# A change to a kernel

A Trainium2 kernel in raw Bass. Each change is traced through the code before it is run; then its result is given, and at the end why.

## The inputs

From the reference program:

~~~python
D_MODEL = 1024
BATCH = 1
SEQ = 1024
DEPTH = 2
CHUNK = 64
HEAD_DIM = 64
N_MIXERS = 2
SWA_Q_HEADS = 16
SWA_KV_HEADS = 4
SWA_WINDOW = 128
SWA_WIN_CHUNKS = SWA_WINDOW // CHUNK
FOX_HEADS = 16
FOX_QBLOCK = 128
D_FF = -(-8 * D_MODEL // (3 * 256)) * 256
ROPE_THETA = 10000.0
RMS_EPS = 1e-6
NEG_INF = -1e30
N_A_LAYERS = (DEPTH + 1) // 2
N_B_LAYERS = DEPTH // 2
kernel_name = "hybrid_swa_sink_fox_trunk"
_drawn_inputs = setup_inputs
def setup_inputs(seed: int = 0) -> dict:
    key = jax.random.key(seed)
    ks = jax.random.split(key, 16)
    f32 = jnp.float32
    D = D_MODEL
    swa_in_w = (SWA_Q_HEADS + 2 * SWA_KV_HEADS) * HEAD_DIM
    fox_in_w = 3 * FOX_HEADS * HEAD_DIM + FOX_HEADS
    x = jax.random.normal(ks[0], (BATCH, SEQ, D), f32)
    norm_mix = 1.0 + 0.05 * jax.random.normal(ks[1], (DEPTH, D), f32)
    norm_ffn = 1.0 + 0.05 * jax.random.normal(ks[2], (DEPTH, D), f32)
    swa_w_in = jax.random.normal(ks[3], (N_A_LAYERS, D, swa_in_w), f32) * D ** -0.5
    swa_sinks = jax.random.normal(ks[4], (N_A_LAYERS, SWA_Q_HEADS), f32)
    swa_w_out = jax.random.normal(ks[5], (N_A_LAYERS, SWA_Q_HEADS * HEAD_DIM, D), f32) * (SWA_Q_HEADS * HEAD_DIM) ** -0.5
    fox_w_in = jax.random.normal(ks[6], (N_B_LAYERS, D, fox_in_w), f32) * D ** -0.5
    fox_f_bias = (jnp.linspace(1.0, 6.0, FOX_HEADS, dtype=f32)[None, :]
                  + 0.1 * jax.random.normal(ks[7], (N_B_LAYERS, FOX_HEADS), f32))
    fox_w_out = jax.random.normal(ks[8], (N_B_LAYERS, FOX_HEADS * HEAD_DIM, D), f32) * (FOX_HEADS * HEAD_DIM) ** -0.5
    ffn_w_gate_up = jax.random.normal(ks[9], (DEPTH, D, 2 * D_FF), f32) * D ** -0.5
    ffn_w_down = jax.random.normal(ks[10], (DEPTH, D_FF, D), f32) * D_FF ** -0.5
    norm_final = 1.0 + 0.05 * jax.random.normal(ks[11], (D,), f32)
    return {"x": x, "norm_mix": norm_mix, "norm_ffn": norm_ffn,
            "swa_w_in": swa_w_in, "swa_sinks": swa_sinks, "swa_w_out": swa_w_out,
            "fox_w_in": fox_w_in, "fox_f_bias": fox_f_bias, "fox_w_out": fox_w_out,
            "ffn_w_gate_up": ffn_w_gate_up, "ffn_w_down": ffn_w_down,
            "norm_final": norm_final}
def setup_inputs(seed=0):
    import zlib
    import numpy as np
    out = dict(_drawn_inputs(seed))
    spreads = {}
    factors = {'swa_sinks': 8.0}
    for name, (base, spread) in spreads.items():
        noise = np.random.default_rng([zlib.crc32(name.encode()), seed]).standard_normal(out[name].shape)
        drawn = base * np.exp(spread * noise) if base else spread * noise
        out[name] = __import__('jax').numpy.asarray(drawn.astype(out[name].dtype))
    for name, factor in factors.items():
        out[name] = (out[name] * factor).astype(out[name].dtype)
    return out
~~~

## The kernel

This version passes the check below. Parts that the changes do not touch are left out, as marked.

~~~python
import numpy as np
from contextlib import ExitStack
import concourse.bass as bass
from concourse import mybir
FP32 = mybir.dt.float32
F32R = mybir.dt.float32r
BF16 = mybir.dt.bfloat16
ALU = mybir.AluOpType
ACT = mybir.ActivationFunctionType
AX = mybir.AxisListType
P = 128
SEQ = 1024
D = 1024
KD = D // P
TT = SEQ // P
HALF = SEQ // 2
HD = 64
CHUNK = 64
SWA_Q, SWA_KV = 16, 4
GQ = SWA_Q // SWA_KV
FOX_H = 16
D_FF = 2816
FT = D_FF // P
DG = 2
DSTEPS = 7 * DG
DP = 4 * DSTEPS
D_REST = FT - KD * DG
# ... lines 28 to 34 stand in the diff
def trunk(nc, x, norm_mix, norm_ffn, swa_w_in, swa_sinks, swa_w_out, fox_w_in, fox_f_bias, fox_w_out,
          w_gate_up, w_down, norm_final, rope, masks, out):
    ctx = ExitStack()
    with ctx:
        base = (nc.sbuf_base + 63) // 64 * 64
        def at(name, kib, shape, dt=FP32):
            return nc.alloc_sbuf_tensor_at(name, shape, dt, offset=base + int(kib * 1024))
        x_t = at("x_t", 0, [P, KD, SEQ])
        fox_p = [[at(f"fox_p{e}{g}", (6 * e, 12 + 8 * e)[g], [P, (6, TT)[g], 2 * P]) for g in range(2)] for e in range(2)]
        swa_p = [at(f"swa_p{i}", 32 + 2 * i, [P, HALF]) for i in range(2)]
        h_hi = at("h_hi", 32, [P, KD, SEQ], F32R)
        h_lo = at("h_lo", 64, [P, KD, SEQ], F32R)
        x_fin = at("x_fin", 32, [P, KD, SEQ])
        score = [at(f"score{i}", (32, 36, 40, 44, 88, 92)[i], [P, SEQ]) for i in range(6)]
        swa_score = [at(f"swa_score{i}", 40 + 2 * i, [P, HALF]) for i in range(4)]
        swa_own = [at(f"swa_own{i}", (136, 48)[i], [P, TT, P]) for i in range(2)]
        swa_crossed = [at(f"swa_crossed{i}", 52 + 4 * i, [P, TT, P]) for i in range(2)]
        fox_loads = [[[at(f"fox_{w}{e}_{n}", k, [P, SEQ], F32R) for w, k in zip(("q_hi", "q_lo", "k"), ks)]
                      for e, ks in enumerate(heads)] + [at(f"fox_v_{n}", kv, [P, TT, P]) if kv else None]
# ... lines 54 to 74 left out
        work_c = at("work_c", 180, [P, SEQ])
# ... lines 76 to 124 left out
        f_bias = small("f_bias", [FOX_H, 1])
        nat_v = small("nat_v", [P, TT])
        nat_y = small("nat_y", [P, TT])
        nat_t = small("nat_t", [P, TT])
        neg_max = [small(f"neg_max{i}", [P, GQ]) for i in range(6)]
        psum_l = [small(f"psum_l{i}", [P, GQ]) for i in range(6)]
        sink_e = [small(f"sink_e{i}", [P, GQ]) for i in range(4)]
        inv_l = [small(f"inv_l{i}", [P, GQ]) for i in range(6)]
        eps_c = small("eps_c", [P, 1])
# ... lines 134 to 139 stand in the diff
        wf_both = at("wf_both", 184 + 0.5, [P, KD, 3 * FOX_H], F32R)
        wf_hi, wf_lo = wf_both[:, :, 0:FOX_H], wf_both[:, :, 2 * FOX_H:3 * FOX_H]
        causal = at("causal", 192, [P, P])
        psum = nc.alloc_psum_tensor("psum", [P, 8 * HALF], FP32)
        bank = [psum[:, i * HALF:(i + 1) * HALF] for i in range(8)]
        x_scr = nc.dram_tensor("x_scr", [P, KD, SEQ], FP32).ap()
        fox_qk = [nc.dram_tensor(f"fox_qk_{w}", [2 * FOX_H * HD, SEQ], FP32).ap() for w in ("hi", "lo")]
        fox_v = nc.dram_tensor("fox_v", [FOX_H // 2 * P, TT, P], FP32).ap()
        hid_scr = nc.dram_tensor("hid_scr", [P, FT, SEQ], FP32).ap()
        t_scr = nc.dram_tensor("t_scr", [P, KH * DG, 4 * HALF], FP32).ap()
        cum_scr = nc.dram_tensor("cum_scr", [FOX_H, SEQ], FP32).ap()
        def sem(name):
            return ctx.enter_context(nc.semaphore(name))
# ... lines 153 to 155 left out
        mm_done = sem("mm_done")
        evac_done = sem("evac_done")
# ... lines 158 to 163 left out
        xin_loaded = [sem(f"xin_loaded{i}") for i in range(TT)]
# ... lines 165 to 168 left out
        h_ready = sem("h_ready")
# ... lines 170 to 177 left out
        rstd_ready = sem("rstd_ready")
        swapped = sem("swapped")
        cos_done = sem("cos_done")
        sin_done = sem("sin_done")
        c_ready = sem("c_ready")
        part_high = sem("part_high")
# ... lines 184 to 189 stand in the diff
        gate_mm = sem("gate_mm")
        gate_v = sem("gate_v")
        gate_a = sem("gate_a")
        gate_stored = sem("gate_stored")
# ... lines 194 to 227 left out
        x_stored = sem("x_stored")
# ... lines 229 to 233 left out
        C_O0 = C_A0 + SWA_IN
        C_F0 = C_O0 + 2 * KD
        C_A1 = C_F0 + KD
        C_O1 = C_A1 + FOX_IN
        C_F1 = C_O1 + 2 * KD
        C_END = C_F1 + KD
        def wait(eng, s, value):
            if not (isinstance(value, int) and value <= 0):
                eng.wait_ge(s, value)
# ... lines 243 to 268 left out
        def a_block(q, i):
            if i in S_OF:
                return a_sum[S_OF[i]][:, :, :]
            strip, k0 = {0: (0, 0), 1: (0, KH), 6: (1, KH)}[i]
# ... lines 273 to 293 left out
        def out_bank(t):
            b = (0, 2, 6)[t % 3]
            return psum[:, b * HALF:b * HALF + D]
        def half(h):
            return slice(h * HALF, (h + 1) * HALF)
        def apart(eng):
            eng.nop(nofuse=True)
        block = ctx.enter_context(nc.Block())
        class Attention:
# ... lines 303 to 315 stand in the diff
                self.p_act, self.p_dve = sem(f"{name}_p_act"), sem(f"{name}_p_dve")
                self.pv_done = sem(f"{name}_pv_done")
                self.oh_done = sem(f"{name}_oh_done")
                self.o_free = sem(f"{name}_o_free")
                self.tiles = [(0, 1), (2, 3), (4,), (5,), (6,), (7,)] if self.fox else [(t,) for t in range(TT)]
# ... lines 321 to 324 left out
                self.blocks = [[[(0, 0, 1), (1, 0, 2)]], [[(2, 0, 3)], [(3, 0, 4)]]] + \
                    [[[(t, 0, 4)], [(t, 4, t - 3)]] for t in range(4, TT)] if self.fox else [[0]] * TT
                self.fills = [len(b) for b in self.blocks]
                self.unit_fills = sum(self.fills)
                self.groups = TT // 2 if self.fox else TT
# ... lines 330 to 353 left out
        swa, fox = Attention("swa"), Attention("fox")
# ... lines 355 to 410 left out
        w_in_view = {"swa": swa_w_in[0].rearrange("(k p) n -> p k n", p=P),
# ... lines 412 to 419 left out
        def _(sp):
            def load_w(c, p, src, n=KD, into=w_raw):
                wait(sp, w_split, c - 1)
                sp.dma_start(into[p][:, 0:n, :], src).then_inc(w_loaded[p], 16)
            def strip(view, m):
                return view[:, :, bass.ds(m * P, P)]
            def load_out_w(c0, view, j):
                load_w(c0 + j, j % 2, strip(view, j % KD))
            def load_out(c0, view, layer):
                sp.wait_ge(mm_done, 2 * (c0 + 1))
# ... lines 430 to 433 left out
            def load_heads(a, u, b):
                wait(sp, a.max_done, 2 * a.steps * (u - 1))
                for e in range(2):
                    q_hi, q_lo, k = fox_operands(u, b)[e]
                    for r in range(2):
                        sp.dma_start(q_hi[rows(r), :].bitcast(FP32), fox_qk[0][bass.ds((2 * u + e) * HD, HD), :])\
                            .then_inc(a.qk_in[b], 16)
                        sp.dma_start(k[rows(r), :].bitcast(FP32), fox_qk[r][bass.ds((FOX_H + 2 * u + e) * HD, HD), :])\
                            .then_inc(a.qk_in[b], 16)
                        sp.dma_start(q_lo[rows(r), :].bitcast(FP32), fox_qk[1][bass.ds((2 * u + e) * HD, HD), :])\
                            .then_inc(a.qk_in[b], 16)
            def load_cum(a, u):
                for e in range(2):
                    wait(sp, a.max_done, a.count(u - 1, e, a.steps - 1) + 1)
                    sp.dma_start(fox_cum(u, e)[:, :], cum_scr[bass.ds(2 * u + e, 1), :].to_broadcast([P, SEQ]))\
                        .then_inc(cum_in[e], 16)
            def load_v(a, u, b):
                wait(sp, a.pv_done, a.groups * (u - 1))
                sp.dma_start(fox_v_of(b)[:, :, :], fox_v[bass.ds(u * P, P), :, :]).then_inc(a.v_in[b], 16)
            def swap_halves(c):
                sp.wait_ge(evac_done, 2 * c + 2)
                wait(sp, c_ready, c)
# ... lines 456 to 462 left out
            def cross_values(i):
                sp.wait_ge(value_high, 2 * (i + 1))
                sp.dma_start(swa_crossed[i][rows(0), 1:TT, :], swa_own[i][rows(0), 1:TT, :]).then_inc(v_crossed[i], 16)
                sp.dma_start(swa_crossed[i][rows(1), 1:TT, :], swa_own[i][rows(1), 0:TT - 1, :]).then_inc(v_crossed[i], 16)
            def load_pair(a, u, b):
                load_heads(a, u, b)
                load_v(a, u, b)
                load_cum(a, u)
            def load_a(layer, j, q):
                r = FT * layer + j
                wait(sp, a_low, NP * (r - 1))
                sp.dma_start(a_raw[q][:, 0, :, :], strip(gu_view[layer], j)).then_inc(a_loaded[q], 16)
                sp.dma_start(a_raw[q][:, 1, :, :], strip(gu_view[layer], FT + j)).then_inc(a_loaded[q], 16)
            def store_hid(layer, j, q):
                sp.wait_ge(hid_done, 2 * (FT * layer + j + 1))
                sp.dma_start(hid_scr[:, bass.ds(j, 1), :], hid_out[q][:, :].unsqueeze(1)).then_inc(hid_stored[q], 16)
# ... lines 479 to 498 left out
            def load_down(layer, c0, stored_x):
# ... lines 500 to 530 left out
                sp.wait_ge(x_stored, stored_x)
# ... lines 532 to 565 left out
                        load_d(0)
                        load_d(1)
                        load_set(3)
                sp.wait_ge(d_prod, base + 48)
                load_set(4)
# ... lines 571 to 589 stand in the diff
                else:
                    for i in range(2):
                        cross_values(i)
                k = 2 if a.fox else 0
                for j in range(2, 4):
                    load_out_w(C_O1 if a.fox else C_O0, w_out_view[a.name], j)
# ... lines 596 to 605 left out
            for t in range(TT):
# ... lines 607 to 617 left out
            for r in range(2):
                sp.dma_start(sinks[rows(r), :], swa_sinks.rearrange("a (n r) -> r a n", r=2)[r].to_broadcast([HD, SWA_Q // 2]),
                             allow_slow_non_contiguous=True).then_inc(const_in, 16)
            load_w(2, 0, strip(w_in_view["swa"], 2))
            for c in range(SWA_IN - SWA_V):
                if c + 3 < SWA_IN:
                    load_w(c + 3, (c + 3) % 2, strip(w_in_view["swa"], c + 3))
# ... lines 625 to 627 left out
            sp.wait_ge(x_stored, 16)
            for j in range(2):
                load_out_w(C_O0, w_out_view["swa"], j)
            attention_loads(swa)
            load_out(C_O0, w_out_view["swa"], 0)
            load_ffn(0, C_F0, 16 * (KD + 1))
            for p in range(2):
                load_w(C_A1 + p, p, strip(w_in_view["fox"], p), into=dw_raw)
            sp.wait_ge(w_split, C_A1 + 2)
# ... lines 637 to 647 stand in the diff
            for t in range(0, TT, 2):
                sp.wait_ge(out_ready[0], t // 2 + 1)
                sp.dma_start(out_view[t], out_tile[t][:, :]).then_inc(out_stored[0], 16)
            for p in range(2):
                sp.wait_ge(out_stored[p], 16 * TT // 2)
        @block.gpsimd
        def _(pool):
# ... lines 655 to 682 left out
            def weight_sums(r, q):
# ... lines 684 to 686 left out
                for n, (dst, in0, in1, op) in enumerate(((0, a10, a11, ALU.add), (1, a00, a10, ALU.subtract),
                                                         (2, a_sum[0][:, :, :], a00, ALU.subtract),
                                                         (3, a01, a_sum[2][:, :, :], ALU.subtract))):
                    wait(pool, a_low, NP * (r - 1) + 3 + n)
                    wait(pool, a_summed, 4 * r + n)
# ... lines 692 to 728 left out
            def sum_squares_out(g):
                used = SQ_USED[g]
                for j in range(2 * KD):
# ... lines 732 to 735 left out
                    wait(pool, sq_used, used)
# ... lines 737 to 757 left out
            def rope_cosine(c):
                pool.wait_ge(evac_done, 2 * c + 2)
                wait(pool, c_ready, c)
# ... lines 761 to 785 left out
        def _(act):
            def high(c, p):
                if isinstance(c, int) and c < SWA_IN:
                    act.wait_ge(w_scaled, c + 1)
                else:
                    act.wait_ge(w_loaded[p], 8 * (c - p) + 16)
                wait(act, mm_done, 2 * c - 2)
                nc.scalar.activation(w_hi[p][:, :, :], w_raw[p][:, :, :], ACT.Copy).then_inc(w_high, 1)
            def d_high(c, p, n=D_REST):
                act.wait_ge(w_loaded[p], 8 * (c - p) + 16)
                wait(act, mm_done, 2 * c - 2)
                nc.scalar.activation(dw_hi[p][:, 0:n, :], dw_raw[p][:, 0:n, :], ACT.Copy).then_inc(w_high, 1)
            def norm_root(k, part=None):
                if k == 0:
                    act.wait_ge(start_sum, TT)
# ... lines 801 to 803 left out
                nc.scalar.activation(nat_y[:, c], norm_ssq(k)[:, c], ACT.Sqrt, bias=eps_c[:, :], scale=1.0 / D)\
                    .then_inc(sd_done, 1)
            def norm_spread(k, part=None):
                rstd = rstd_ffn if k % 2 else rstd_lin
                for h in range(2) if part is None else (part,):
                    act.wait_ge(bc_done, 2 * k + h + 1)
                    nc.scalar.activation(rstd[:, half(h)], bank[6 + h], ACT.Copy).then_inc(rstd_ready, 1)
            def part_high_of(p, before, scale, s, value):
                act.wait_ge(s, value)
                wait(act, stored[p], 16 * (before - p))
                nc.scalar.activation(part_hi[p][:, :], work_c[:, :], ACT.Copy, scale=scale).then_inc(part_high, 1)
            def value_copy(p, n, into, before=None):
                if before is not None:
                    act.wait_ge(stored[p], before)
                for h in range(2):
                    act.wait_ge(part_t, 2 * n + h + 1)
                    nc.scalar.activation(into[p][:, half(h)], bank[4 + h], ACT.Copy).then_inc(value_high, 1)
            def store_part(p, before, dst, m):
# ... lines 822 to 831 stand in the diff
                act.wait_ge(a.max_done, n + 1)
                if a.fox:
                    for i, t in enumerate(a.tiles[s]):
                        sc = score[sl][:, fox_at(t):fox_at(t) + fox_w(t)]
                        last = nc.scalar.activation(sc, sc, ACT.Exp, bias=neg_max[sl][:, i:i + 1], scale=-1.0,
# ... lines 837 to 839 left out
                for b in range(4):
                    at0 = slice(b * P, (b + 1) * P)
                    nc.scalar.activation(swa_score[sl][:, at0], bank[s % 4][:, at0], ACT.Exp,
                                         bias=neg_max[sl][:, b:b + 1], scale=-SCALE,
                                         accum_out=psum_l[sl][:, b:b + 1] if b < 1 else None)
                nc.scalar.activation(sink_e[sl][:, :], sink_e[sl][:, :], ACT.Exp).then_inc(a.exp_done, 1)
            def probs_high(a, u, e, s):
# ... lines 847 to 850 left out
                wait(act, a.pv_done, a.groups * u + g - 1)
# ... lines 852 to 858 left out
                else:
                    nc.scalar.activation(swa_p[par][:, :], tb, ACT.Copy).then_inc(a.p_act, 1)
            def result_high(a, u, e, s):
                g = a.group(s)
                act.wait_ge(a.pv_done, a.groups * u + g + 1)
                if a.fox:
                    apart(act)
                    nc.scalar.activation(o_hi[g // 2][:, bass.ds(u, 1), g % 2 * 2 * P:(g % 2 + 1) * 2 * P],
                                         bank[O_BANK][:, 0:2 * P].unsqueeze(1), ACT.Copy).then_inc(a.oh_done, 1)
                else:
                    nc.scalar.activation(swa_out(o_hi, u, s), swa_result(), ACT.Copy).then_inc(a.oh_done, 1)
# ... lines 870 to 893 left out
            def update_out(c0, g, layer):
                k, r0 = g + 1, FT * layer
                for j in range(2 * KD):
# ... lines 897 to 899 left out
                    act.wait_ge(evac_done, 2 * (c0 + j) + 2)
# ... lines 901 to 905 left out
                    if h:
                        act.dma_start(x_scr[:, m, :], x_t[:, m, :]).then_inc(x_stored, 16)
# ... lines 908 to 917 left out
            def update_ffn(c0, k, c_next=None):
                def pair(i, ahead):
                    for p in range(2):
                        c, m = c0 + 2 * i + p, 2 * i + p
                        for h in range(2):
                            act.wait_ge(evac_done, 2 * c + h + 1)
                            apart(act)
                            dst = (h_hi if c_next else x_fin)[:, bass.ds(m, 1), half(h)]
                            nc.scalar.activation(dst, x_t[:, bass.ds(m, 1), half(h)], ACT.Copy,
                                                 scale=gains[:, k + 1, bass.ds(m, 1)]).then_inc(hi_done, 1)
                            squares(m, k, h)
                        if c_next:
                            act.dma_start(x_scr[:, bass.ds(m, 1), :], x_t[:, bass.ds(m, 1), :]).then_inc(x_stored, 16)
# ... lines 931 to 937 left out
            def weight_high(r, q, i):
# ... lines 939 to 942 left out
                wait(act, *prod_at(r - 1, i))
                nc.scalar.activation(a_hi[i][:, :, :], a_block(q, i), ACT.Copy).then_inc(a_high, 1)
            def block_high(layer, i):
# ... lines 946 to 950 left out
                nc.scalar.activation(b_hi[i][:, :, :], src[:, :, :], ACT.Copy).then_inc(b_high, 1)
            def set_part_high(layer, k):
                act.wait_ge(set_in[k], 16 * (layer + 1))
                nc.scalar.activation(set_hi[k][:, :], set_full[k][:, :], ACT.Copy).then_inc(set_high, 1)
            def down_weight_high(layer, c):
# ... lines 956 to 966 left out
                nc.scalar.activation(a_hi[c % NP][:, :, :], d_operand(g, i, w), ACT.Copy).then_inc(d_ahigh, 1)
            def down_block_high(layer, n):
                act.wait_ge(d_block_in[n % 4], d_loads(layer, n))
                nc.scalar.activation(b_hi[D_SLOT[n]][:, :, :], d_full[D_SLOT[n]][:, :, :], ACT.Copy).then_inc(d_bhigh, 1)
# ... lines 971 to 981 left out
            def products_act(r, q, first=False, last=False, layer=0, c0=0):
                bk = lambda i: prod_bank(q, i)
                act.wait_ge(*prod_at(r, 0))
                wait(act, c_done, 4 * r - 3)
                nc.scalar.activation(p1_keep[:, :], bk(0), ACT.Copy).then_inc(p1_kept, 1)
# ... lines 987 to 992 left out
                wait(act, p57_kept, r)
                nc.scalar.activation(p5_keep[:, :], bk(2), ACT.Copy).then_inc(p5_kept, 1)
# ... lines 995 to 1003 left out
                wait(act, c_done, 4 * r)
                nc.scalar.activation(u2_keep[:, :], bk(4), ACT.Copy).then_inc(u2_kept, 1)
# ... lines 1006 to 1036 left out
            for t in range(TT):
                ps, here = start_ps(t), (slice(None), slice(None), slice(t * P, (t + 1) * P))
                act.wait_ge(xin_t, t + 1)
                nc.scalar.activation(h_hi[here], ps, ACT.Copy)
                nc.scalar.activation(x_t[here], ps, ACT.Copy).then_inc(start_copy, 1)
# ... lines 1042 to 1044 left out
            act.wait_ge(start_copy, TT)
            act.dma_start(x_scr[:, :, :], x_t[:, :, :]).then_inc(x_stored, 16)
# ... lines 1047 to 1056 left out
            act.wait_ge(x_stored, 16)
# ... lines 1058 to 1064 left out
            nc.scalar.activation(wf_hi, wf_raw[:, :, :], ACT.Copy).then_inc(gate_w, 1)
            def fox_in_pair(i, scale, first=False):
                for p in range(2):
                    m = 2 * i + p
                    c = C_A1 + m
                    high(c + 2, p)
                    if not (first and p == 0):
                        store_part(1 - p, m - 1, fox_qk, m - 1)
                    part_high_of(p, m, scale, evac_done, 2 * c + 2)
            fox_in_pair(0, -1.0, True)
            act.wait_ge(gate_v, 6)
            nc.scalar.activation(gate[3][:, :], gate[2][:, :], ACT.Exp).then_inc(gate_a, 1)
            act.wait_ge(gate_v, 7)
            nc.scalar.activation(gate[5][:, :], gate[4][:, :], ACT.Ln).then_inc(gate_a, 1)
            with act.Fori(1, 4) as i:
# ... lines 1080 to 1102 stand in the diff
            update_ffn(C_F1, 3)
            norm_root(4)
            act.wait_ge(newton, NEWTON_STEPS * 7)
            for t in range(1, TT, 2):
                act.wait_ge(out_t, t + 1)
                nc.scalar.activation(out_tile[t][:, :], out_bank(t), ACT.Copy, scale=nat_y[:, t:t + 1])\
# ... lines 1109 to 1112 left out
        def _(dve):
            V = nc.vector
            def low(c, p):
                dve.wait_ge(w_high, c + 1)
                V.tensor_tensor(w_lo[p][:, :, :], w_raw[p][:, :, :], w_hi[p][:, :, :].bitcast(FP32), ALU.subtract)\
                    .then_inc(w_split, 1)
# ... lines 1119 to 1138 left out
            def norm_diag(k, part=None):
# ... lines 1140 to 1142 left out
                V.tensor_tensor(diag[:, c, :], ident[:, :].unsqueeze(1).to_broadcast([P, n, P]),
                                nat_y[:, c].unsqueeze(2).to_broadcast([P, n, P]), ALU.mult).then_inc(diag_done, 1)
            def scale_half(c, h, dst, src):
                dve.wait_ge(mm_done, 2 * c + h + 1)
                V.tensor_tensor(dst[:, half(h)], src, rstd_lin[:, half(h)], ALU.mult).then_inc(evac_done, 1)
            def part_low_of(p, n, scale):
                dve.wait_ge(part_high, n + 1)
# ... lines 1150 to 1160 stand in the diff
                ps = psum[:, e * SEQ:(e + 1) * SEQ]
                dve.wait_ge(a.qk_done, n + 1)
                if a.fox:
                    if s == 0:
                        dve.wait_ge(cum_in[e], 16 * u + 16)
                    apart(dve)
                    for i, t in enumerate(a.tiles[s]):
                        here = slice(fox_at(t), fox_at(t) + fox_w(t))
                        last = V.tensor_tensor_reduce(out=score[sl][:, here], in0=ps[:, here],
                                                      in1=fox_cum(u, e)[:, 0:fox_w(t)],
                                                      scale=SCALE, scalar=3.0e38, op0=ALU.add, op1=ALU.min,
# ... lines 1172 to 1174 left out
                V.tensor_reduce(neg_max[sl][:, :], bank[s % 4].rearrange("p (b w) -> p b w", b=4), AX.X, ALU.min)\
# ... lines 1176 to 1184 left out
            def inverse(a, u, e, s):
# ... lines 1186 to 1191 left out
                else:
                    V.tensor_reduce(psum_l[sl][:, 1:4], swa_score[sl][:, P:4 * P].rearrange("p (b w) -> p b w", b=3),
                                    AX.X, ALU.add).then_inc(a.rows_done, 1)
                    dve.wait_ge(a.rows_done, n + 1)
                    V.tensor_tensor(psum_l[sl][:, :], psum_l[sl][:, :], sink_e[sl][:, :], ALU.add)\
                        .then_inc(a.sum_done, 1)
                    dve.wait_ge(a.sum_done, n + 1)
                    V.reciprocal(inv_l[sl][:, :], psum_l[sl][:, :]).then_inc(a.inv_done, 1)
            def probs_copy(a, u, e, s):
                g = a.group(s)
                if a.fox and s:
                    wait(dve, a.pv_done, a.groups * u + g - 1)
# ... lines 1204 to 1207 left out
                if not a.fox and s % 2:
                    wait(dve, a.pv_done, a.groups * u + g - 1)
                    dve.wait_ge(a.t_done, a.fill(u, e, s) + 1)
                    V.tensor_copy(swa_p[g % 2][:, :], a.bank_of(e, s, 0)[0]).then_inc(a.p_dve, 1)
            def result_low(a, u, e, s):
                g = a.group(s)
                dve.wait_ge(a.oh_done, a.groups * u + g + 1)
                if a.fox:
                    at0 = (slice(None), bass.ds(u, 1), slice(g % 2 * 2 * P, (g % 2 + 1) * 2 * P))
                    V.tensor_tensor(o_lo[g // 2][at0], bank[O_BANK][:, 0:2 * P].unsqueeze(1), o_hi[g // 2][at0].bitcast(FP32),
                                    ALU.subtract).then_inc(a.o_free, 1)
# ... lines 1219 to 1248 left out
            def add_strip(c, m, p):
                for h in range(2):
                    dve.wait_ge(mm_done, 2 * c + h + 1)
                    xs = x_t[:, bass.ds(m, 1), half(h)]
                    V.tensor_tensor(xs, bank[2 * p + h].unsqueeze(1), xs, ALU.add).then_inc(evac_done, 1)
            def update_out(c0, layer, back, k):
                for j in range(2 * KD):
# ... lines 1256 to 1260 left out
                    dve.wait_ge(mm_done, 2 * (c0 + j) + 2)
                    V.tensor_tensor(x_t[:, m, half(h)], bank[j % 4], x_t[:, m, half(h)], ALU.add).then_inc(evac_done, 2)
# ... lines 1263 to 1268 left out
                    if j == KD + 3:
                        dve.wait_ge(rstd_ready, 2 * k + 1)
# ... lines 1271 to 1277 left out
            def update_ffn(c0, c_next=None):
                def low_part(k):
                    for h in range(2):
                        dve.wait_ge(hi_done, 2 * k + h + 1)
                        V.scalar_tensor_tensor(out=h_lo[:, k, half(h)], in0=x_t[:, k, half(h)],
                                               scalar=gains[:, 2, k:k + 1], in1=h_hi[:, k, half(h)].bitcast(FP32),
                                               op0=ALU.mult, op1=ALU.subtract).then_inc(h_ready, 1)
# ... lines 1285 to 1307 left out
            def blocks_dve(layer, k):
                n0, t0 = 4 * layer, 4 * layer
                def mixed(dst, in0, in1):
                    V.tensor_tensor(dst[:, :, :], in0[:, :, :], in1[:, :, :], ALU.subtract).then_inc(t_dve, 1)
                dve.wait_ge(rstd_ready, 2 * k + 2)
# ... lines 1313 to 1331 left out
            def hidden_mixed(layer, r, i):
                n, (even, odd) = 4 * (KH * DG * layer + i), hid_out
                dve.wait_ge(hid_done, 2 * (r + 1))
                wait(dve, t_stored, 16 * (KH * DG * layer + i))
                V.tensor_tensor(t_out[:, 0, :], even[:, half(1)], even[:, half(0)], ALU.subtract).then_inc(t_made, 1)
                V.tensor_tensor(t_out[:, 1, :], odd[:, half(1)], even[:, half(1)], ALU.subtract).then_inc(t_made, 1)
                dve.wait_ge(t_made, n + 1)
                V.tensor_tensor(t_out[:, 2, :], odd[:, half(1)], t_out[:, 0, :], ALU.subtract).then_inc(t_made, 1)
                dve.wait_ge(t_made, n + 3)
                V.tensor_tensor(t_out[:, 3, :], odd[:, half(0)], t_out[:, 2, :], ALU.subtract).then_inc(t_made, 1)
# ... lines 1342 to 1352 left out
            def down_dve(layer, c0):
                base = DP * layer
                for c in range(DP):
# ... lines 1356 to 1361 left out
                    wait(dve, d_add, base + c - 3)
# ... lines 1363 to 1371 left out
            def products_dve(r, j, q, first=False, last=False, layer=0, c0=0):
# ... lines 1373 to 1379 left out
                wait(dve, hid_done, 2 * (r - 1))
# ... lines 1381 to 1387 left out
                wait(dve, c_done, 4 * r - 2)
# ... lines 1389 to 1398 left out
                wait(dve, hid_stored[q], 8 * (r - q))
# ... lines 1400 to 1424 left out
            def ffn(layer, c0, k, stored_x):
# ... lines 1426 to 1430 left out
                dve.wait_ge(x_stored, stored_x)
# ... lines 1432 to 1445 left out
            for t in range(TT):
                here = (slice(None), slice(None), slice(t * P, (t + 1) * P))
                dve.wait_ge(start_copy, t + 1)
                V.tensor_tensor(h_lo[here], start_ps(t), h_hi[here].bitcast(FP32), ALU.subtract).then_inc(h_ready, 1)
                wait(dve, start_sum, t)
# ... lines 1451 to 1456 left out
            dve.wait_ge(rstd_ready, 2)
            def rope_finish(c):
# ... lines 1459 to 1464 left out
                if c == 0:
                    dve.wait_ge(x_stored, 16)
                if c < SWA_Q // 2:
                    V.scalar_tensor_tensor(out=swa_q[:, c, :], in0=work_b[:, :], scalar=-1.0, in1=rope_part[:, :],
                                           op0=ALU.mult, op1=ALU.subtract).then_inc(c_ready, 1)
# ... lines 1470 to 1484 left out
            for p in range(SWA_V):
                c = SWA_IN - SWA_V + p
                wait(dve, value_high, 2 * p)
# ... lines 1488 to 1500 left out
            dve.wait_ge(rstd_ready, 6)
            dve.wait_ge(gate_w, 1)
            V.memset(wf_both[:, :, FOX_H:2 * FOX_H].bitcast(FP32), 0.0).then_inc(gate_w, 1)
            V.tensor_tensor(wf_lo, wf_raw[:, :, :], wf_hi.bitcast(FP32), ALU.subtract).then_inc(gate_w, 1)
            def fox_in_strip(m, p, scale=-1.0):
                wait(dve, part_low, m)
# ... lines 1507 to 1514 left out
            def gate_step(ins):
                gate_at[0] += 1
                ins.then_inc(gate_v, 1)
                dve.wait_ge(gate_v, gate_at[0])
# ... lines 1519 to 1529 left out
            gate_step(V.tensor_tensor(G[1], G[3], G[1], ALU.subtract))
# ... lines 1531 to 1537 left out
            gate_step(V.scalar_tensor_tensor(out=G[5], in0=G[5], scalar=-1.0 / SCALE, in1=G[0],
                                             op0=ALU.mult, op1=ALU.add))
            gate_step(V.memset(G[2], 1.0))
            gate_step(V.tensor_tensor_scan(G[7], G[2], G[5], 0.0, ALU.mult, ALU.add))
            assert gate_at[0] == GATE_STEPS, gate_at
# ... lines 1543 to 1556 stand in the diff
            update_ffn(C_F1)
            norm_factor(4)
            for t in range(0, TT, 2):
                dve.wait_ge(out_t, t + 1)
                V.tensor_scalar(out_tile[t][:, :], out_bank(t), nat_y[:, t:t + 1], None, ALU.mult)\
                    .then_inc(out_ready[0], 1)
        @block.tensor
        def _(pe):
            T = nc.tensor
            def columns(m, k, h):
                return m[k][:, half(h)] if isinstance(m, list) else m[:, k, half(h)]
            def chunk(c, p, n, mh, ml, ready=None, after=None, w=(w_hi, w_lo)):
                whi, wlo = w[0][p], w[1][p]
                pe.wait_ge(w_split, c + 1)
                for h in range(2):
                    wait(pe, evac_done, 2 * c + h - 3)
# ... lines 1573 to 1579 left out
                    last.then_inc(mm_done, 1)
# ... lines 1581 to 1611 left out
            def values_t(c, free):
                pe.wait_ge(evac_done, 2 * c + 2)
                for h in range(2):
                    wait(pe, *free)
# ... lines 1616 to 1619 left out
            def value_chunks(c0, pairs, freed, early=()):
                def pair(i, first):
                    for p in range(2):
                        c = c0 + 2 * i + p
                        n = 2 * i + p
                        def after(h):
                            if h == 0 and not (first and p == 0):
                                values_t(c - 1, freed(n - 1))
                        chunk(c, p, KD, h_hi, h_lo, None, after)
                pair(0, True)
                if pairs > 1:
                    with pe.Fori(1, pairs) as i:
                        pair(i, False)
                if early:
                    pe.wait_ge(const_ready, 4)
                    pe.wait_ge(evac_done, 2 * (c0 + 1))
                for s in early:
                    qk(swa, 0, 0, s)
                values_t(c0 + 2 * pairs - 1, freed(2 * pairs - 1))
# ... lines 1639 to 1642 left out
            def h_wait(base):
                def ready(h, k):
                    pe.wait_ge(h_ready, base + 2 * k + h + 1)
                return ready
            def qk(a, u, e, s, b=0):
                n = a.count(u, e, s)
                at0 = e * SEQ
                wait(pe, a.max_done if a.fox else a.exp_done, n - (1 if a.fox else 3))
# ... lines 1651 to 1653 left out
                if s == 0 and e == 0 and a.fox:
                    pe.wait_ge(a.qk_in[b], 96 * (u - b + 2))
                if a.fox:
                    q_hi, q_lo, key = fox_operands(u, b)[e]
                    for t in a.tiles[s]:
                        qs, w = slice(t * P, (t + 1) * P), fox_w(t)
                        for cc in range(0, w, HALF):
                            ww = min(HALF, w - cc)
                            ps = psum[:, at0 + fox_at(t) + cc:at0 + fox_at(t) + cc + ww]
# ... lines 1663 to 1669 left out
                else:
                    for b in range(4):
                        c = 2 * s + b // 2
                        first = (c - 1) * CHUNK if c % 2 else c * CHUNK
# ... lines 1674 to 1684 left out
            def transposes(a, u, e, s):
# ... lines 1686 to 1688 left out
                for j, blocks in enumerate(a.blocks[s]):
                    tb, ago = a.bank_of(e, s, j)
                    if a.fox:
                        wait(pe, *fox_copied(u, a.local(e, s) + j - ago))
                    else:
                        wait(pe, *swa_copied(n - ago))
# ... lines 1695 to 1702 left out
            def pv(a, u, e, s, b=0):
# ... lines 1704 to 1711 left out
                wait(pe, a.o_free, a.groups * u + g)
                if g == 0 and not a.fox:
                    pe.wait_ge(v_crossed[u // 2], 32)
                if g == 0 and a.fox:
                    pe.wait_ge(a.v_in[b], 8 * (u - b + 2))
# ... lines 1717 to 1737 left out
            def out_early(a, i):
                if i < 2 * a.steps - 2:
                    return
                if i == 2 * a.steps - 2:
                    pe.wait_ge(w_split, (C_O1 if a.fox else C_O0) + 1)
# ... lines 1743 to 1747 left out
            def pair_pe(a, pi, first, last, b=0):
                for i in range(2 * a.steps):
# ... lines 1750 to 1755 left out
                    if done := a_done(a, pi, i, first):
# ... lines 1757 to 1759 left out
            def attention(a):
                pe.wait_ge(const_ready, 4)
                pe.wait_ge(evac_done, 2 * (C_O1 if a.fox else C_O0))
                pe.wait_ge(rstd_ready, 6 if a.fox else 2)
# ... lines 1764 to 1769 stand in the diff
                        for d in (1, 2):
                            pair_pe(a, 2 * i + d, False, False, d % 2)
                pair_pe(a, a.units // 2 - 1, False, True, 1)
            def out_projection(a, c0, k, layer):
# ... lines 1774 to 1776 left out
                for m in range(2):
                    out_first(a, m, range(early_tiles(a), KD), False).then_inc(mm_done, 2)
                for j in range(2, 2 * KD):
                    h, p = j // KD, j % 2
                    pe.wait_ge(w_split, c0 + j + 1)
                    if j >= 4:
                        pe.wait_ge(evac_done, 2 * (c0 + j - 3))
                    for i in range(KD):
                        T.matmul(bank[j % 4], w_hi[p][:, i, :], o_hi[h][:, i, :], start=i == 0, stop=False)
                        T.matmul(bank[j % 4], w_hi[p][:, i, :], o_lo[h][:, i, :], start=False, stop=False)
                        last = T.matmul(bank[j % 4], w_lo[p][:, i, :], o_hi[h][:, i, :], start=False, stop=i == KD - 1)
                    last.then_inc(mm_done, 2)
# ... lines 1789 to 1811 left out
            def products(r, q):
                wait(pe, c_done, 4 * (r - 1))
                for i in range(NP):
                    product(r, q, i)
            def ffn(layer, c0, k):
                r0, b0 = FT * layer, NP * layer
                pe.wait_ge(evac_done, 2 * (c0 - 1))
# ... lines 1819 to 1863 left out
            for t in range(TT):
                pe.wait_ge(xin_loaded[t], 16)
                if t >= 4:
                    pe.wait_ge(start_copy, t - 3)
                    pe.wait_ge(h_ready, t - 3)
                for k in range(KD):
                    at0 = t % 4 * D + k * P
                    last = T.transpose(psum[:, at0:at0 + P], start_x[t][:, k * P:(k + 1) * P], ident[:, :])
                last.then_inc(xin_t, 1)
            def start_wait(h, k):
                if k == 0:
                    pe.wait_ge(h_ready, TT if h else TT // 2 + 1)
                    pe.wait_ge(start_copy, TT if h else TT // 2 + 1)
            linear(C_A0, KD, h_hi, h_lo, start_wait, norm=0)
            linear_rest(C_A0, 5, KD, h_hi, h_lo)
            value_chunks(C_A0 + 10, 1, lambda n: (value_high, 2 * n), range(SWA_EARLY))
            attention(swa)
            out_projection(swa, C_O0, 1, 0)
            ffn(0, C_F0, 1)
            linear(C_A1, KD, h_hi, h_lo, h_wait(TT), norm=2, w=(dw_hi, dw_lo))
            pe.wait_ge(gate_w, 3)
            for h in range(2):
                for k in range(KD):
                    dst = bank[4 + h][0:3 * FOX_H, :]
                    T.matmul(dst, wf_both[:, k, :], h_hi[:, k, half(h)], start=k == 0, stop=False)
# ... lines 1889 to 1895 stand in the diff
            pe.wait_ge(hi_done, 32)
            pe.wait_ge(evac_done, 2 * C_END)
            for t in range(TT):
                if t == 3:
# ... lines 1900 to 1902 left out
                for k in range(KD):
                    last = T.transpose(out_bank(t)[:, k * P:(k + 1) * P], x_fin[:, k, t * P:(t + 1) * P], ident[:, :])
# ... lines 1905 to 1907 left out
def _constants():
    half_d = HD // 2
# ... lines 1910 to 1936 left out
~~~

## The check

Each version is built for the chip and then run in the instruction-level simulator with its race detector on. The run must end, and the outputs must be finite and agree with the reference within bounds. A version can fail by a data race, a semaphore race, a deadlock, NaN or inf, wrong values, a read of memory that it has not written, or a refusal by the build. The simulator fills memory that was never written with NaN and refuses most reads of bytes that still belong to an earlier tile.

## Change 1, to the kernel above

~~~diff
--- before.py
+++ after.py
@@ -28,7 +28,7 @@
 KH = KD // 2
 SWA_IN = (SWA_Q + 2 * SWA_KV) * HD // P
 SWA_V = SWA_KV * HD // P
-FOX_IN = 3 * FOX_H * HD // P
+FOX_IN = 2 * FOX_H * HD // P
 EPS = 1e-6
 SCALE = HD ** -0.5
 BIG = 1e30
@@ -134,6 +134,10 @@
         warm = small("warm", [P, 1])
         start_ssq = small("start_ssq", [P, TT])
         part_hi = [at(f"part_hi{i}", 120 + 4 * i, [P, SEQ], F32R) for i in range(2)]
+        wv_hi = [at(f"wv_hi{g}", (0, 120)[g], [P, KD, HALF], F32R) for g in range(2)]
+        wv_raw = [at(f"wv_raw{g}", (16, 172)[g], [P, KD, HALF]) for g in range(2)]
+        wv_lo = [at(f"wv_lo{g}", (16, 172)[g], [P, KD, HALF], F32R) for g in range(2)]
+        value_out = [at(f"value_out{i}", 196 + 2 * i, [P, HALF]) for i in range(4)]
         value_part = [at(f"value_part{i}", 120 + 4 * i, [P, SEQ]) for i in range(2)]
         part_lo = [at(f"part_lo{i}", 128 + 4 * i, [P, SEQ], F32R) for i in range(2)]
         wf_raw = at("wf_raw", 184, [P, KD, FOX_H])
@@ -184,6 +188,12 @@
         part_low = sem("part_low")
         value_high = sem("value_high")
         part_t = sem("part_t")
+        wv_in = [sem(f"wv_in{g}") for g in range(2)]
+        wv_high = sem("wv_high")
+        wv_low = sem("wv_low")
+        value_mm = sem("value_mm")
+        value_out_done = sem("value_out_done")
+        value_stored = sem("value_stored")
         stored = [sem(f"stored{i}") for i in range(2)]
         gate_in = sem("gate_in")
         gate_w = sem("gate_w")
@@ -303,13 +313,15 @@
             def __init__(self, name):
                 self.name, self.fox = name, name == "fox"
                 self.units = FOX_H if self.fox else SWA_KV
-                self.qk_in = [sem(f"{name}_qk_in{e}") for e in range(2)]
-                self.v_in = [sem(f"{name}_v_in{e}") for e in range(2)]
+                if self.fox:
+                    self.qk_in = [sem(f"{name}_qk_in{e}") for e in range(2)]
+                    self.v_in = [sem(f"{name}_v_in{e}") for e in range(2)]
+                else:
+                    self.rows_done = sem(f"{name}_rows_done")
+                    self.sum_done = sem(f"{name}_sum_done")
                 self.qk_done = sem(f"{name}_qk_done")
                 self.max_done = sem(f"{name}_max_done")
                 self.exp_done = sem(f"{name}_exp_done")
-                self.rows_done = sem(f"{name}_rows_done")
-                self.sum_done = sem(f"{name}_sum_done")
                 self.inv_done = sem(f"{name}_inv_done")
                 self.norm_done = sem(f"{name}_norm_done")
                 self.t_done = sem(f"{name}_t_done")
@@ -571,19 +583,24 @@
                 load_set(5)
                 for m in range(2, KD):
                     load_d(m)
+            def load_values(g):
+                v0 = 2 * FOX_H * HD + g * HALF
+                sp.dma_start(wv_raw[g][:, :, :], w_in_view["fox"][:, :, v0:v0 + HALF]).then_inc(wv_in[g], 16)
             def attention_loads(a):
                 if a.fox:
                     sp.wait_ge(gate_stored, 16)
-                    sp.wait_ge(stored[0], 16 * FOX_H + 16)
-                    sp.wait_ge(x_stored, 16 * (2 * KD + 1))
-                    load_pair(a, 0, 0)
-                sp.wait_ge(mm_done, 2 * (C_O1 if a.fox else C_O0))
+                    sp.wait_ge(stored[0], 16 * FOX_H)
+                    load_heads(a, 0, 0)
+                    sp.wait_ge(value_stored, 16 * TT)
+                    load_v(a, 0, 0)
+                    load_cum(a, 0)
+                    sp.wait_ge(value_mm, 2 * TT)
+                    sp.wait_ge(stored[1], 16 * FOX_H)
+                    load_pair(a, 1, 1)
+                    sp.wait_ge(value_stored, 2 * 16 * TT)
+                else:
+                    sp.wait_ge(mm_done, 2 * C_O0)
                 if a.fox:
-                    load_heads(a, 1, 1)
-                    for p in range(2):
-                        sp.wait_ge(stored[p], 16 * FOX_H + 16 * FOX_H // 4)
-                    load_v(a, 1, 1)
-                    load_cum(a, 1)
                     with sp.Fori(1, a.units // 4) as i:
                         for b in range(2):
                             load_pair(a, 2 * i + b, b)
@@ -637,11 +654,21 @@
             f0 = 3 * FOX_H * HD
             sp.dma_start(wf_raw[:, :, :], w_in_view["fox"][:, :, f0:f0 + FOX_H]).then_inc(gate_in, 16)
             sp.dma_start(f_bias[:, :], fox_f_bias.rearrange("a h -> h a"), allow_slow_non_contiguous=True).then_inc(gate_in, 16)
-            with sp.Fori(1, FOX_IN // 2) as i:
+            for p in range(2):
+                load_w(C_A1 + 2 + p, p, strip(w_in_view["fox"], 2 + p))
+            sp.wait_ge(x_stored, 16 * (2 * KD + 1))
+            sp.wait_ge(h_ready, TT + 2 * KD)
+            sp.wait_ge(rstd_ready, 6)
+            load_values(0)
+            with sp.Fori(2, FOX_IN // 2) as i:
                 for p in range(2):
                     load_w(C_A1 + 2 * i + p, p, strip(w_in_view["fox"], 2 * i + p))
             for j in range(2):
                 load_out_w(C_O1, w_out_view["fox"], j)
+            sp.wait_ge(evac_done, 2 * C_O1)
+            sp.wait_ge(stored[0], 16 * FOX_H)
+            sp.wait_ge(stored[1], 16 * FOX_H)
+            load_values(1)
             attention_loads(fox)
             load_out(C_O1, w_out_view["fox"], 1)
             load_ffn(1, C_F1, 16 * (3 * KD + 1))
@@ -822,10 +849,18 @@
                 act.wait_ge(part_low, before + 1)
                 for t, d in ((part_hi, dst[0]), (part_lo, dst[1])):
                     act.dma_start(d[bass.ds(m * P, P), :], t[p][:, :].bitcast(FP32)).then_inc(stored[p], 16)
-            def store_value(p, m):
-                act.wait_ge(value_high, 2 * (SWA_V + m + 1))
-                act.dma_start(fox_v[bass.ds(m * P, P), :, :].rearrange("p t d -> p (t d)"), value_part[p][:, :])\
-                    .then_inc(stored[p], 16)
+            def values_high(g):
+                act.wait_ge(wv_in[g], 16)
+                nc.scalar.activation(wv_hi[g][:, :, :], wv_raw[g][:, :, :], ACT.Copy).then_inc(wv_high, 1)
+            def value_tile(n):
+                g, t = n // TT, n % TT
+                act.wait_ge(value_mm, n + 1)
+                wait(act, value_stored, 16 * (n - 3))
+                nc.scalar.activation(value_out[n % 4][:, :], bank[4 + n % 4], ACT.Copy, scale=nat_y[:, t:t + 1])\
+                    .then_inc(value_out_done, 1)
+                act.wait_ge(value_out_done, n + 1)
+                act.dma_start(fox_v.rearrange("(u p) t d -> p u t d", p=P)[:, 4 * g:4 * g + 4, t, :],
+                              value_out[n % 4][:, :].rearrange("p (u d) -> p u d", u=4)).then_inc(value_stored, 16)
             def exps(a, u, e, s):
                 n = a.count(u, e, s)
                 sl = a.ring(e, s)
@@ -1080,23 +1115,15 @@
                 fox_in_pair(i, -1.0)
             act.wait_ge(gate_v, GATE_STEPS)
             act.dma_start(cum_scr[:, :], gate[7][:, :]).then_inc(gate_stored, 16)
+            values_high(0)
             with act.Fori(4, 8) as i:
                 fox_in_pair(i, 1.0)
-            def value_pair(i, first=False):
-                for p in range(2):
-                    m = 2 * i + p
-                    high(C_A1 + 16 + m + 2, p)
-                    if first and p == 0:
-                        store_part(1, 15, fox_qk, 15)
-                    else:
-                        store_value(1 - p, m - 1)
-                    value_copy(p, SWA_V + m, value_part, 16 * FOX_H + 8 * (m - p))
             nc.scalar.activation(warm[:, :], eps_c[:, :], ACT.Exp)
-            value_pair(0, True)
-            with act.Fori(1, 4) as i:
-                value_pair(i)
-            store_value(1, FOX_H // 2 - 1)
-            act.wait_ge(x_stored, 16 * (2 * KD + 1))
+            store_part(1, 15, fox_qk, 15)
+            for n in range(2 * TT):
+                value_tile(n)
+                if n == 2:
+                    values_high(1)
             attention(fox)
             update_out(C_O1, 2, 1)
             ffn(1, C_F1, 3)
@@ -1150,11 +1177,10 @@
                 V.scalar_tensor_tensor(out=part_lo[p][:, :], in0=work_c[:, :], scalar=scale,
                                        in1=part_hi[p][:, :].bitcast(FP32), op0=ALU.mult, op1=ALU.subtract)\
                     .then_inc(part_low, 1)
-            def value_strip(c, p, n):
-                dve.wait_ge(value_high, 2 * n)
-                for h in range(2):
-                    scale_half(c, h, work_c, bank[2 * p + h])
-                low(c + 2, p)
+            def values_low(g):
+                dve.wait_ge(wv_high, g + 1)
+                V.tensor_tensor(wv_lo[g][:, :, :], wv_raw[g][:, :, :], wv_hi[g][:, :, :].bitcast(FP32), ALU.subtract)\
+                    .then_inc(wv_low, 1)
             def scores(a, u, e, s):
                 n = a.count(u, e, s)
                 sl = a.ring(e, s)
@@ -1543,14 +1569,11 @@
             with dve.Fori(2, 4) as i:
                 for p in range(2):
                     fox_in_strip(2 * i + p, p)
+            values_low(0)
             with dve.Fori(4, 8) as i:
                 for p in range(2):
                     fox_in_strip(2 * i + p, p, 1.0)
-            dve.wait_ge(part_low, FOX_H)
-            with dve.Fori(0, 4) as i:
-                for p in range(2):
-                    m = 2 * i + p
-                    value_strip(C_A1 + 16 + m, p, SWA_V + m)
+            values_low(1)
             attention(fox)
             update_out(C_O1, 1, 2, 3)
             ffn(1, C_F1, 3, 16 * (3 * KD + 1))
@@ -1764,6 +1787,8 @@
                 for i in range(a.ahead["qk"]):
                     if a.fox or i >= SWA_EARLY:
                         qk(a, *a_step(a, 0, i, False))
+                if a.fox:
+                    pe.wait_ge(value_out_done, 2 * TT)
                 pair_pe(a, 0, True, False)
                 if a.fox:
                     with pe.Fori(0, a.units // 4 - 1) as i:
@@ -1889,7 +1914,19 @@
                     last = T.matmul(dst, wf_both[:, k, :], h_lo[:, k, half(h)], start=False, stop=k == KD - 1)
             last.then_inc(gate_mm, 1)
             linear_rest(C_A1, 8, KD, h_hi, h_lo)
-            value_chunks(C_A1 + 16, 4, lambda n: (value_high, 2 * (SWA_V + n)))
+            for n in range(2 * TT):
+                g, t = n // TT, n % TT
+                tokens, ps = slice(t * P, (t + 1) * P), bank[4 + n % 4]
+                if t == 0:
+                    pe.wait_ge(wv_low, g + 1)
+                wait(pe, value_out_done, n - 3)
+                if n < 2:
+                    pe.wait_ge(gate_v, 2)
+                for k in range(KD):
+                    T.matmul(ps, h_hi[:, k, tokens], wv_hi[g][:, k, :], start=k == 0, stop=False)
+                    T.matmul(ps, h_lo[:, k, tokens], wv_hi[g][:, k, :], start=False, stop=False)
+                    last = T.matmul(ps, h_hi[:, k, tokens], wv_lo[g][:, k, :], start=False, stop=k == KD - 1)
+                last.then_inc(value_mm, 1)
             attention(fox)
             out_projection(fox, C_O1, 3, 1)
             ffn(1, C_F1, 3)
~~~

### Trace

1. Hunks in order.
 - `FOX_IN` goes from 24 to 16, so `C_O1 = C_A1 + 16`.
 - New SBUF: `wv_hi` (16 KiB each at 0 and 120), `wv_raw` and `wv_lo` (at 16 and 172), and `value_out` (four 2 KiB slots at 196 to 204).
 - New semaphores: `wv_in[2]`, `wv_high`, `wv_low`, `value_mm`, `value_out_done` and one `value_stored`.
 - `Attention`: `qk_in` and `v_in` exist only for fox; `rows_done` and `sum_done` only for swa.
 - SP: `load_values`, re-ordered fox attention loads, and the weight loop split at pair 1.
 - ACT: `values_high`, `value_tile`, and a static loop over 16 tiles.
 - DVE: `values_low` twice, with the value strips gone.
 - PE: a wait on `value_out_done` before `pair_pe`, and 16 value tiles in banks 4 to 7.

2. Strip counters. ACT `fox_in_pair(7, 1.0)` reaches m = 15 and calls `high(C_A1 + 17, 1)`, which is `C_O1 + 1`. SP loads strips 2 and 3 outside the loop, 4 to 15 inside it, then `C_O1` and `C_O1 + 1`. The value matmuls do not increment `mm_done`, `evac_done` or `w_split`. The 16 strips therefore fill exactly `C_A1` to `C_O1 - 1`, and `pe.wait_ge(evac_done, 2 * C_O1)` can be met.

3. Value layout. For g = 0, v0 = 2048 and columns 2048 to 2559 hold units 0 to 3. For g = 1, v0 = 2560 and the columns hold units 4 to 7. The stationary operand `h_hi[:, k, tokens]` is [128, 128] and the moving one is [128, 512], so the output is 128 tokens by 512 columns of fp32, exactly one bank. The store puts token p, tile t, unit 4g+u, column d at `fox_v` row (4g+u)*128+p. `load_v` reads rows `u * P` in that order. The scale `nat_y[:, t:t + 1]` is per token, which is now the partition. SP waits for `rstd_ready` 6 before load 0, so the norm 2 chain has passed. The values are right in form.

4. Is `x_t` (0 to 32 KiB) dead when `wv_raw[0]` (16 to 32) is loaded? Its stores number 1 + 8 + 8 = 17, giving 272 = `16 * (2 * KD + 1)`. The low parts read it until `h_ready` = 8 + 16 = 24 = `TT + 2 * KD`. The squares precede `rstd_ready` 6. All three waits stand before `load_values(0)`, and `wv_hi[0]` is written only after `wv_in[0]`. That closes.

5. `wv_hi[1]` (120 to 136) covers both `part_hi` and both `part_lo`. Per parity there are 8 strips of two DMAs, so 8 * 32 = 256 = `16 * FOX_H`. SP waits for 256 on both parities before `load_values(1)`, and strip 15's store comes from `store_part(1, 15, ...)` before the tile loop. `work_c` at 180 to 184 was last read by part 15, whose `part_low` precedes that store. Other tenants of 172 to 188 are in left-out lines.

6. Can the second half hang? ACT does tiles 0, 1, 2, then `values_high(1)`. Its load needs `evac_done` and the two `stored` counts, all from work issued before tile 0. DVE then runs `values_low(1)`, and PE tile 8 waits for `wv_low` 2. No cycle.

7. Banks. Tile n uses bank 4 + n % 4. PE waits `value_out_done, n - 3` before reusing a bank, so for n = 4 tile 0's evacuation is complete. Banks 4 and 5 held the gate sums: ACT passed `gate_v` at `GATE_STEPS` before `values_high(0)`, and PE tile 0 follows `wv_low` 1. Banks 6 and 7 were read before `rstd_ready` 6, in the same chain. `qk` for fox uses banks 0 to 3, and transposes wait for `value_out_done` 16.

8. `fox_p` spans 0 to 28 KiB over the value weights. It is written only from transposes, which PE issues after `value_out_done` 16. `score` overlays `h_hi` and `h_lo`, but its writer waits for `qk_done` from a matmul after the value matmuls. The Trainium skill's TensorE page says matmuls complete in program order. Both close. The places of the fox load buffers are in left-out lines.

9. The `value_out` ring. ACT copies into slot n % 4 after `wait(act, value_stored, 16 * (n - 3))`, then issues `act.dma_start(...).then_inc(value_stored, 16)`.
 - n = 0 to 3: the threshold is 0 or less, so there is no wait. Four stores go out, one per slot, on the one semaphore.
 - n = 4: the wait is for 16, meant as "store 0 has left slot 0". Stores 0, 1, 2 and 3 may all be in flight, worth up to 64.
 - n = 8: the wait is for 80, meant as stores 0 to 4, with 5, 6 and 7 able to be in flight.
 - n = 15: the wait is for 192, with stores 12 to 14 able to be in flight.
 Does anything tie the count to store 0? ACT waits for `value_out_done` before each DMA, which orders only the copy. No other wait on store completion stands between.

10. Could the common ACT queue give the order? The Trainium skill's DMA page says completion is not FIFO per issuing engine. It also says that a DMA's 16 is made of separate increments by the engines it uses, and that two DMAs in flight on one semaphore can satisfy a count before the earlier has landed. At n = 4 the 16 can be made up of increments from stores 0 to 3, with part of slot 0 still unread, and the ACT copy then overwrites it.

11. The SP wait repeats this. `sp.wait_ge(value_stored, 16 * TT)` is 128, meant as tiles 0 to 7, and `load_v(a, 0, 0)` follows. ACT does not stop for SP after tile 7: at n = 8 it needs only 80 before it issues store 8. Increments of stores 8 to 10 can join the 128 while part of store 7 is missing from `fox_v`. The later wait for `2 * 16 * TT` = 256 is the full total, so it is unambiguous. `load_pair(a, 1, 1)` sits before it, and reads unit 1 rows behind the ambiguous 128 and `value_mm` 16.

12. Do the kept lines have partial waits like this? `stored[p]` at `16 * (before - p)` is 32 per earlier strip of that parity, which is all issued so far. `hid_stored[q]` at `8 * (r - q)` is all issued for slot q. The old value store was also per parity, and its 272 was guarded by `value_copy` waiting for 272 before the next store of parity 0. Those counts allow only one set of increments; `value_stored` does not.

13. Forecast. Arithmetic, banks, large-buffer lifetimes and progress all hold as far as printed. The fault is the single `value_stored`, shared by up to four stores in flight and waited on at intermediate values. It is met on ACT at n = 4, wait value 16, whatever the schedule, since stores 0 to 3 are issued without any completion wait. The SP wait at 128 comes later. The slot overwrite is its consequence, so a semaphore race is the likely report. The remaining doubt is whether the detector credits order to stores of one queue.

Verdict before the run: it fails with a semaphore race (chance of passing: 17 in 100).

### Result

The version failed with a semaphore race.

~~~text
SemaphoreRace: Activation (I-3332) waits for semaphore $148 value_stored >= 16, which can be met by Activation (I-3315) (incremented it to 16) and also by Activation (I-3329) (incremented it to 64): on hardware the wait may pass after either.
~~~

## Trying a fix

Steps 9 to 11 found this: value_stored >= 16 before tile 4 can be met out of the 64 that four stores add. Waiting for 16 * n before store n puts each increment after all counted ones, curing ACT's waits and SP's 128 without another semaphore.

~~~diff
--- before.py
+++ after.py
@@ -856,8 +856,8 @@
                 g, t = n // TT, n % TT
                 act.wait_ge(value_mm, n + 1)
-                wait(act, value_stored, 16 * (n - 3))
                 nc.scalar.activation(value_out[n % 4][:, :], bank[4 + n % 4], ACT.Copy, scale=nat_y[:, t:t + 1])\
                     .then_inc(value_out_done, 1)
                 act.wait_ge(value_out_done, n + 1)
+                wait(act, value_stored, 16 * n)
                 act.dma_start(fox_v.rearrange("(u p) t d -> p u t d", p=P)[:, 4 * g:4 * g + 4, t, :],
                               value_out[n % 4][:, :].rearrange("p (u d) -> p u d", u=4)).then_inc(value_stored, 16)
~~~

One value store is in flight at a time, so every count is the total issued. Copy n follows ACT's wait for 16 * (n - 1), which covers store n - 4 and frees the slot. SP's 128 means tiles 0 to 7, because store 8 is issued after that count. Stores wait on nothing later, so no cycle appears. The main risk is a hidden overlap of the new buffers at 172 or 196 with tenants in left-out lines. Chance of passing: 70 in 100.

The patched version passed the check.

The run confirms that the race on `value_stored` is gone and that nothing else in the check was hidden behind it; the patched version was not run on a chip. The patch cures the fault but adds more order than the four slots need: stores no longer overlap one another. "every count is the total issued" holds for ACT's waits; SP can meet 128 after store 8 is issued. The feared overlap at 172 or 196 concerned left-out lines.

## Why change 1 failed

The deciding rule comes from the DMA page of the Trainium skill: when DMAs in flight share a semaphore, a wait meant for an earlier one can pass before it has landed, because a later one's increments fill the count. An increment outside a count is safe when ordered after the wait or after the counted increments, and the stores had neither order.

A chip could be harmed (not run): the copy could overwrite part of a slot still unread, and SP could load `fox_v` before tile 7 has landed.

The trace in hindsight. Steps 9 and 10 decided it, and hold. Step 5 is false in "Other tenants of 172 to 188 are in left-out lines": `wf_raw` at 184 and `wf_both` at 184.5 are printed inside that range. Their readers precede the `evac_done` wait of `2 * C_O1`, so no fault follows. Step 11's second ambiguous wait, 128 on SP, keeps its number in the patched version and is now exact, because store 8 is issued only after ACT has waited for the same count. The result settles step 13's doubt: the checker does not take the issue of all four stores on one queue as enough order to make this count exact. Steps 5 and 8 left other buffers to omitted lines; the patched version raised nothing there.

To carry over. When a change adds a ring of DMA stores counted on one semaphore, take each intermediate wait and total the increments of every store that can be issued before the wait passes, leaving out those ordered after the increments that the wait counts. If the total exceeds the waited value, the wait does not identify the store it is meant for.
